# A change to a kernel

A Trainium2 kernel in raw Bass. Each change is traced through the code before it is run; then its result is given, and at the end why.

## The inputs

From the reference program:

~~~python
D_MODEL = 1024
BATCH = 1
SEQ = 1024
DEPTH = 2
N_MIXERS = 3
EPS = 1e-6
D_FF = 4 * D_MODEL
MLSTM_HEADS = 4
MLSTM_DV = D_MODEL // MLSTM_HEADS
MLSTM_DQK = MLSTM_DV // 2
MLSTM_CHUNK = 128
GATE_SOFTCAP = 15.0
MLSTM_QK = MLSTM_HEADS * MLSTM_DQK
MLSTM_IN = 2 * MLSTM_QK + 2 * D_MODEL + 2 * MLSTM_HEADS
DIFF_HEADS = 8
DIFF_DH = D_MODEL // (2 * DIFF_HEADS)
DIFF_DV = 2 * DIFF_DH
Q_BLOCK = 128
ROPE_THETA = 10000.0
SSD_INNER = 2 * D_MODEL
SSD_HEADDIM = 64
SSD_HEADS = SSD_INNER // SSD_HEADDIM
SSD_GROUPS = 8
SSD_STATE = 128
SSD_CONV = 4
SSD_CHUNK = 128
SSD_BC = SSD_GROUPS * SSD_STATE
SSD_CONV_DIM = SSD_INNER + 2 * SSD_BC
SSD_IN = SSD_INNER + SSD_CONV_DIM + SSD_HEADS
kernel_name = 'hybrid_mlstm_diffattn_ssd_trunk'
~~~

The reference program's inputs, by name, type and shape:

~~~text
x: float32 [1, 1024, 1024]
ln_mix: float32 [2, 1024]
ln_mlp: float32 [2, 1024]
w_up: float32 [2, 1024, 4096]
w_down: float32 [2, 4096, 1024]
ln_f: float32 [1024]
mlstm_w_in: float32 [1, 1024, 3080]
mlstm_b_gate: float32 [1, 8]
mlstm_norm: float32 [1, 1024]
mlstm_w_out: float32 [1, 1024, 1024]
diff_w_in: float32 [1, 1024, 3072]
diff_lam: float32 [1, 4, 64]
diff_norm: float32 [1, 128]
diff_w_out: float32 [1, 1024, 1024]
ssd_w_in: float32 [0, 1024, 6176]
ssd_conv_w: float32 [0, 4, 4096]
ssd_conv_b: float32 [0, 4096]
ssd_dt_bias: float32 [0, 32]
ssd_A_log: float32 [0, 32]
ssd_D: float32 [0, 32]
ssd_norm: float32 [0, 2048]
ssd_w_out: float32 [0, 2048, 1024]
~~~

## The kernel

This version passes the check below. Parts that the changes do not touch are left out, as marked.

~~~python
import math
import concourse.bass as bass
from concourse import mybir
from contextlib import ExitStack
import numpy as np
D = 1024
S = 1024
P = 128
NT = D // P
HALF = S // 2
NB = S // P
DFF = 4 * D
MH = 4
MV = D // MH
MQ = MV // 2
AH = 8
# ... lines 17 to 19 left out
PIECE = 2
# ... lines 21 to 34 left out
def rope_constants():
    dh = D // (2 * AH)
    inv = (np.float32(10000.0) ** (-np.arange(0, dh, 2, dtype=np.float32) / np.float32(dh))).astype(np.float32)
    ang = np.arange(S, dtype=np.float32)[None, :] * inv[:, None]
# ... lines 39 to 43 left out
        self.engine, self.sem, self.base, self.n = engine, sem, 0, 0
# ... lines 45 to 59 left out
def trunk(nc, x, ln_mix, ln_mlp, w_up, w_down, ln_f, m_w_in, m_b, m_norm, m_w_out,
# ... lines 61 to 68 left out
    EARLY = [NT - n for n in LATE]
    EARLY_AT = [[(1, 0), (1, 1), (2, 0), (2, 1), (3, 0), (3, 1), (4, 0), (4, 1), (5, 1), (6, 1)],
                [(1, 0), (1, 1), (2, 0), (2, 1), (3, 0), (3, 1), (4, 0), (4, 1), (5, 0), (5, 1), (6, 0), (7, 0)]]
# ... lines 72 to 78 stand in the diff
    def tokens(role):
        return 2 - role
    UNITS = 8
    STAGES = 7
    UP_A = ["a11", "a12u", "s", "s", "a21", "s", "a22u"]
    DOWN_A = ["a11", "s", "s", "a21", "s", "a22d", "a12d"]
# ... lines 85 to 119 left out
    def norm_at(e, half=1):
# ... lines 121 to 132 left out
    with ExitStack() as ctx:
        def sem(name):
            return ctx.enter_context(nc.semaphore(name))
        def sb(name, shape, dt=f32, stack=ctx):
            return stack.enter_context(nc.sbuf_tensor(name, shape, dt))
# ... lines 138 to 142 left out
        acc = sb("acc", [P, 2, HALF])
        with ExitStack() as s:
            a12d = sb("a12d", [P, 4, HALF], stack=s)
        relu = sb("relu", [P, 2, HALF])
        sq = sb("sq", [P, 2, HALF])
        ident = sb("ident", [P, P])
# ... lines 149 to 151 left out
        gains = sb("gains", [P, 6 * NT + 1])
# ... lines 153 to 177 left out
        def piece(t, d, half):
# ... lines 179 to 181 left out
        with ExitStack() as s:
# ... lines 183 to 190 left out
            rows_hl = sb("rows_hl", [P, S], f32r, stack=s)
            sel = sb("sel", [P, 2, P], f32r, stack=s)
            selc = sb("selc", [P, 64], stack=s)
        with ExitStack() as s:
            q_hi = sb("q_hi", [P, 2, S], f32r, stack=s)
            q_lo = sb("q_lo", [P, 2, S], f32r, stack=s)
            swap = sb("swap", [P, 2, S], stack=s)
            cosb = sb("cosb", [P, S], stack=s)
            sinb = sb("sinb", [P, S], stack=s)
            a_next = sb("a_next", [P, 3, S], stack=s)
            k_st = sb("k_st", [P, 2, S], f32r, stack=s)
            ee = sb("ee", [P, 2, S], stack=s)
# ... lines 203 to 205 left out
        def y_parts(layer):
            def part(which):
                def at(d, half):
                    return b_ring[2][:, which, 2 * d + half] if d < IN_RING[layer] else piece(one[which], d, half)
                return at
            return part(0), part(1)
        a11 = sb("a11", [P, 4, HALF])
# ... lines 213 to 216 left out
        RAW = {"a11": a11, "a12u": a12u, "a12d": a12d, "a21": a21, "a22u": a22u, "a22d": a22d, "s": s_blk}
# ... lines 218 to 223 left out
            return t.rearrange("p (k n) c -> p k (n c)", n=2)
        def h_block(i, role, q):
            half = tokens(role)
# ... lines 227 to 233 stand in the diff
        mv_cur, mk_cur, mq_cur = m_cur[:, 0:2], m_cur[:, 2], m_cur[:, 3]
        kw, em, pm, qs = (cb[:, 2 * j:2 * j + 2] for j in range(4))
        hnf = flat(hn[:, :, :])
# ... lines 237 to 239 left out
        g_li, g_nb = hnf[0:MH, 0:S], hnf[0:MH, S:2 * S]
        g_m = m_cur[0:MH, 0]
        g_out = m_cur[:, 1]
        gain = gains[:, 0:5 * NT].rearrange("p (e t) -> p e t", t=NT)
        ROW = [0, 2, 1, 3, 4]
        mgain = gains[:, 5 * NT:6 * NT]
        gain_rows = relu[0:6 * NT + 1, 1, 0:P]
        vtok = relu[:, :, :].rearrange("p a b -> p (a b)").rearrange("p (n d) -> p n d", d=P)
        o8 = sq[:, :, :].rearrange("p a b -> p (a b)").rearrange("p (n d) -> p n d", d=P)
        dps = ctx.enter_context(nc.psum_tensor("dps", [P, 2, HALF], f32))
        aps = ctx.enter_context(nc.psum_tensor("aps", [P, 4, HALF], f32))
        mps = ctx.enter_context(nc.psum_tensor("mps", [P, 2, HALF], f32))
        def x_bank(q):
            return aps[:, 2 * q:2 * q + 2]
        def z_bank(q):
# ... lines 255 to 261 stand in the diff
        x_ld = [sem(f"x_ld{d}") for d in range(NT)]
        w_ld = [sem("w_ld0"), sem("w_ld1")]
        w_split = sem("w_split")
        first_hi, second_hi = sem("first_hi"), sem("second_hi")
        const_ok = sem("const_ok")
        half_done = sem("half_done")
# ... lines 268 to 271 left out
        raw_ld = {n: sem(f"{n}_ld") for n in ("a11", "a12u", "a12d", "a21", "a22u", "a22d")}
# ... lines 273 to 284 left out
        xt_done, xt_copied = sem("xt_done"), sem("xt_copied")
        x_copied = sem("x_copied")
        sq_ready, sq_added, sq_summed = sem("sq_ready"), sem("sq_added"), sem("sq_summed")
# ... lines 288 to 292 left out
        dve_chain, act_chain, pool_chain = sem("dve_chain"), sem("act_chain"), sem("pool_chain")
# ... lines 294 to 318 left out
        def _(sp):
            def load_panel(g, slot, src):
                if g is not None:
                    sp.wait_ge(w_split, g - 2)
                sp.dma_start(w_raw[:, slot], src).then_inc(w_ld[slot], 16)
# ... lines 324 to 332 left out
            for j in range(2):
                sp.dma_start(gbias[32 * j:32 * j + MH, 0:1],
                             m_b[0, MH * j:MH * (j + 1)].rearrange("(p t) -> p t", t=1)).then_inc(const_ld, 16)
            sp.dma_start(lam[:, :, :], a_lam[0].partition_broadcast(P)).then_inc(const_ld, 16)
# ... lines 337 to 347 left out
            def load_tables():
                sp.wait_ge(hs_done, half_stage(0, UNITS - 1, 4, 1))
                sp.dma_start(cosb[:, :], cos_t).then_inc(cs_ld, 16)
                sp.dma_start(sinb[:, :], sin_t).then_inc(cs_ld, 16)
# ... lines 352 to 442 left out
            def load_a(name, src):
                sp.dma_start(RAW[name][:, :, :], src).then_inc(raw_ld[name], 16)
# ... lines 445 to 456 left out
            def mlp_loads(layer):
                if layer == 0:
                    sp.wait_ge(y_out, 4 * MH)
                else:
                    sp.wait_ge(oy_out, 2 * AH)
# ... lines 462 to 522 left out
        def _(pool):
            nc.gpsimd.memset(w_raw[:, 0], 0.0).then_inc(const_ok, 1)
            nc.gpsimd.memset(ident[:, :], 0.0).then_inc(pool_chain, 1)
# ... lines 526 to 529 left out
            nc.gpsimd.affine_select(out=ident[:, :], in_=ident[:, :], compare_op=ALU.not_equal,
# ... lines 531 to 539 left out
            def low_part(g, slot, high, value):
                pool.wait_ge(high, value)
                for t in range(0, NT, PIECE):
                    last = nc.gpsimd.tensor_tensor(w_lo[:, slot, t:t + PIECE], w_raw[:, slot, t:t + PIECE],
                                                   w_hi[:, slot, t:t + PIECE].bitcast(f32), ALU.subtract)
                last.then_inc(w_split, 1)
                elsewhere[0] += 1
            def split(g, slot, use, first=False, piece=NT, free=None, to=None):
                hi, lo = (w_hi[:, slot], w_lo[:, slot]) if to is None else to
                pool.wait_ge(w_ld[slot], 16 * use)
                if not first:
                    pool.wait_ge(half_done, 2 * (g - 1) if free is None else free)
                cuts = [slice(t, t + piece) for t in range(0, NT, piece)]
                for cut in cuts:
                    last = nc.gpsimd.tensor_tensor(hi[:, cut], w_raw[:, slot, cut],
                                                   ones[:, :].unsqueeze(1).broadcast_to([P, piece, P]), ALU.mult)
                last.then_inc(pool_chain, 1)
                pool.wait_ge(pool_chain, 4 + g - elsewhere[0])
                for cut in cuts:
# ... lines 559 to 565 stand in the diff
                    split(start + 2 * i, 1, i + (start + 1) // 2)
                    split(start + 1 + 2 * i, 0, i + (start + 1) // 2)
            def split_early(layer, start, end):
                hi, lo = y_parts(layer)
                if start > 0:
                    pool.wait_ge(half_done, 2 * G_OUT[layer])
                    if layer == 1:
                        pool.wait_ge(on_ready, AH - 1)
                elif layer == 0:
                    pool.wait_ge(p_ready, 8 * (MH - 1))
                else:
                    pool.wait_ge(rot_ready, 2 * AH)
                for t in range(start, end):
# ... lines 579 to 582 left out
                    for half in range(2):
                        cuts = [slice(c, c + PIECE * P) for c in range(0, HALF, PIECE * P)]
                        if layer == 1 and t >= BY_ACT:
                            pool.wait_ge(y_act_hi, 2 * (t - BY_ACT) + half + 1)
                        else:
                            for cut in cuts:
                                y = h[:, t, half * HALF + cut.start:half * HALF + cut.stop]
                                last = nc.gpsimd.tensor_tensor(
                                    piece(hi, t, half)[:, cut].rearrange("p (b c) -> p b c", c=P),
                                    y.rearrange("p (b c) -> p b c", c=P),
                                    ones[:, :].unsqueeze(1).broadcast_to([P, PIECE, P]), ALU.mult)
                            last.then_inc(y_early_hi, 1)
                            pool.wait_ge(y_early_hi, early_at(layer, t, half))
                        for cut in cuts:
                            y = h[:, t, half * HALF + cut.start:half * HALF + cut.stop]
                            last = nc.gpsimd.tensor_tensor(piece(lo, t, half)[:, cut], y,
                                                           piece(hi, t, half)[:, cut].bitcast(f32), ALU.subtract)
                        last.then_inc(y_early, 1)
            def rotate(hd, j):
                x, partner = a_next[:, j], swap[:, j]
                pool.wait_ge(swapped[j], 64 * hd + 64)
                cuts = [slice(c, c + PIECE * P) for c in range(0, S, PIECE * P)]
# ... lines 605 to 612 left out
            def rotate_first(j):
                x, partner = a_next[:, j], swap[:, j]
                for half in range(2):
                    pool.wait_ge([first_swapped, swapped][half][j], 64)
                    done = first_rot if half == 0 else pool_rot
                    cuts = [slice(c, c + PIECE * P) for c in range(half * HALF, (half + 1) * HALF, PIECE * P)]
# ... lines 619 to 637 left out
            def a_sums(layer, unit):
# ... lines 639 to 643 left out
                for q in range(2):
                    pool.wait_ge(a_ready, half_stage(layer, unit - 1, 4 if up else 5, q))
                    nc.gpsimd.tensor_tensor(half_of(s_blk, q), half_of(a21, q), half_of(RAW[a22], q),
                                            ALU.add).then_inc(a_added, 1)
                pool.wait_ge(raw_ld["a11"], loaded_at(layer, unit))
# ... lines 649 to 668 left out
            for layer in range(2):
# ... lines 670 to 685 left out
                if layer == 0:
                    elsewhere[0] += 4
                    pool.wait_ge(cs_ld, 32)
# ... lines 689 to 696 left out
        def _(pe):
# ... lines 698 to 732 left out
            def sum_squares(e, to=mps):
                pe.wait_ge(act_ready, 16 * (e + 1))
                sum_half(0, to)
                sum_half(1, to).then_inc(ss_done, 1)
# ... lines 737 to 768 left out
            UP_OUT = ["x", "z", "z", "x", "x", "z", "x"]
            DOWN_OUT = ["x", "z", "x", "x", "z", "x", "z"]
# ... lines 771 to 806 left out
            def half_product(layer, unit, s, q, hook=None, first=None):
# ... lines 808 to 810 left out
                to = (x_bank if (UP_OUT if up else DOWN_OUT)[s] == "x" else z_bank)(q)
# ... lines 812 to 814 left out
                for n in range(2):
# ... lines 816 to 829 left out
                    if first is not None and n == 0:
                        last.then_inc(first, 1)
# ... lines 832 to 885 left out
            def second_tiles(layer, half, start, end):
                g, (hi, lo) = G_OUT[layer] + 1, y_parts(layer)
                slot, to = g % 2, aps[:, SECOND[layer][half]]
                if half == start == 0:
                    pe.wait_ge(w_split, g)
                for k in range(start, end):
                    rh, rl = piece(hi, k, half), piece(lo, k, half)
                    nc.tensor.matmul(to, w_hi[:, slot, k], rh, start=(k == 0), stop=False)
                    nc.tensor.matmul(to, w_lo[:, slot, k], rh, start=False, stop=False)
                    last = nc.tensor.matmul(to, w_hi[:, slot, k], rl, start=False, stop=(k == NT - 1))
# ... lines 896 to 910 left out
            def sum_pair(p):
                pe.wait_ge(sq_added, p + 1)
                for j in range(NB):
                    first = p == 0 and j == 0
                    last = nc.tensor.matmul(mps[:, 0, j:j + 1], squares_of(2 * p)[:, j // 4, (j % 4) * P:(j % 4 + 1) * P],
                                            ones[:, 0:1], start=first, stop=True, skip_group_check=not first)
                last.then_inc(ss_done if p == NT // 2 - 1 else sq_summed, 1)
            pe.wait_ge(const_ok, 4)
            for s in range(NT + 2):
                if s < NT:
                    d, b = s, 2 * (s % 2)
                    if d >= 2:
                        pe.wait_ge(xt_copied, d - 1)
                        pe.wait_ge(x_copied, d - 1)
                    pe.wait_ge(x_ld[d], 16)
# ... lines 926 to 934 stand in the diff
                if s >= 2:
                    d, to, both = s - 2, slice(0, 32 + MH), slice(0, 96 + MH)
                    if d == 0:
                        pe.wait_ge(gate_split, 1)
                    for half in range(2):
                        pe.wait_ge(act_ready, 2 * d + half + 1)
                        rh, rl = (piece(v, d, half) for v in one)
                        if d > 0:
                            nc.tensor.matmul(dps[to, half], w_hi[:, 0, d, to], rl, start=False, stop=False)
                        last = nc.tensor.matmul(dps[both, half], w_hi[:, 0, d, both], rh, start=(d == 0),
                                                stop=(d == NT - 1))
                        if d == 0:
# ... lines 947 to 954 stand in the diff
                pe.wait_ge(gate_act, 2)
                for c in range(NB):
                    last = nc.tensor.transpose(aps[:, c // 4, (c % 4) * P:(c % 4 + 1) * P],
                                               g_out[:, c * P:(c + 1) * P], ident[:, :])
# ... lines 959 to 966 left out
            def mlstm_chunks(hd, inputs, feed, early=lambda s, half: None):
                keys, vals, queries = inputs
                pe.wait_ge(nm_ready, hd + 1)
                for s in range(NB + 1):
                    if s < NB:
                        c, n, b = s, 8 * hd + s, s % 2
                        tok = slice(c * P, (c + 1) * P)
# ... lines 974 to 976 left out
                        nc.tensor.transpose(aps[:, b, 0:P], keys[:, tok], ident[:, :])
                        for j in range(2):
                            nc.tensor.transpose(aps[:, b, (1 + j) * P:(2 + j) * P], vals[:, j, tok], ident[:, :])
# ... lines 980 to 1048 left out
            def scores(hd, m, first=False):
# ... lines 1050 to 1053 left out
                for c in range(2):
# ... lines 1055 to 1057 left out
                    for o in range(0, w, HALF):
                        e = max(min(w, o + HALF), o + 2 * P)
                        to = aps[:, 2 * c + o // HALF, 0:e - o]
# ... lines 1061 to 1148 left out
            def last_rows(half):
                pe.wait_ge(on_ready, AH + half)
# ... lines 1151 to 1162 left out
            attention_rest(AH - 1, lambda n: None, last_fill)
# ... lines 1164 to 1166 left out
            pe.wait_ge(exp_done, 2 * 8 * AH)
# ... lines 1168 to 1177 left out
            def last_sums(squares, first=False):
                for j in range(4):
                    last = nc.tensor.matmul(aps[:, 1, 4 + j:5 + j], squares[:, j * P:(j + 1) * P], ones[:, 0:1],
                                            start=(first and j == 0), stop=True,
                                            skip_group_check=not (first and j == 0))
# ... lines 1183 to 1185 left out
            last_sums(acc[:, 1], first=True)
            pe.wait_ge(last_square, 2)
            last_sums(a11[:, 1]).then_inc(ss_done, 1)
# ... lines 1189 to 1192 left out
                out_block(n)
        @block.scalar
        def _(act):
# ... lines 1196 to 1202 stand in the diff
                act.dma_start(w_raw[:, 0, :, 32 * j:32 * j + MH],
                              m_w_in[0][:, gcol0 + MH * j:gcol0 + MH * (j + 1)]
                              .rearrange("(t p) n -> p t n", p=P)).then_inc(gate_ld, 16)
            act.wait_ge(const_ok, 2)
            nc.scalar.activation(small[:, 0, 1:2], ident[:, 0:1], ACT.Square)
            act.wait_ge(gain_ready, 1)
            def emit(e, d, half, n, ready, value):
                cut = slice(half * HALF, (half + 1) * HALF)
                act.wait_ge(ready, value)
                act.wait_ge(act_ready, n - 1)
                src = h[:, d, cut]
                last = nc.scalar.activation(sq[:, half], src, ACT.Square)
                if half == tokens(1):
                    last = nc.scalar.activation(b_ring[d // 4][:, 0, d % 4], src, ACT.Copy,
# ... lines 1217 to 1219 left out
            def second_high_part(layer):
# ... lines 1221 to 1223 left out
                nc.scalar.activation(w_hi[:, 0], w_raw[:, 0], ACT.Copy).then_inc(second_hi, 1)
            def split_y(layer, between=None):
                for half in range(2):
                    if half == 1 and between is not None:
                        between()
                    if layer == 0:
                        act.wait_ge(y_out, 4 * (MH - 1) + 2 * (half + 1))
                    else:
                        act.wait_ge(oy_out, 2 * (AH - 1) + half + 1)
                    for t in range(EARLY[layer], NT):
                        cut = slice(half * HALF, (half + 1) * HALF)
                        nc.scalar.activation(piece(one[0], t, half), h[:, t, cut], ACT.Copy).then_inc(ysplit, 1)
# ... lines 1236 to 1244 left out
            def a_split(layer, unit, j):
# ... lines 1246 to 1257 left out
                elif name == "a11":
                    act.wait_ge(raw_ld["a11"], loaded_at(layer, unit))
# ... lines 1260 to 1265 left out
                nc.scalar.activation(kt_view(A_HI[a % 3]), half_of(RAW[name], q), ACT.Copy).then_inc(a_hi, 1)
            def b_split(layer, unit, s, q):
# ... lines 1268 to 1272 left out
                to = tiles_of(b_ring[g % 3][:, 0], q)
# ... lines 1274 to 1288 left out
                else:
# ... lines 1290 to 1298 left out
                    src = [h11, h11, h11, h12, h22, h11, h21][s]
# ... lines 1300 to 1307 left out
            def copy_out(layer, unit, s, q):
                act.wait_ge(hs_done, half_stage(layer, unit, s, q))
                if s == 0:
                    nc.scalar.activation(tiles_of(h11, q), x_bank(q), ACT.Copy).then_inc(p1_read, 1)
                elif s == 2:
                    nc.scalar.activation(tiles_of(h22, q), z_bank(q), ACT.Copy).then_inc(p5_read, 1)
                elif s == 3:
                    nc.scalar.activation(tiles_of(h12, q), x_bank(q), ACT.Copy).then_inc(u2_read, 1)
# ... lines 1316 to 1322 left out
            def last_emit(layer, n):
# ... lines 1324 to 1334 left out
                if e == 4:
                    to = h[:, d, cut]
                else:
                    to = piece(one[0], d, half)
# ... lines 1339 to 1413 left out
            def first_high_part(n):
# ... lines 1415 to 1420 left out
                nc.scalar.activation(w_hi[:, g % 2], w_raw[:, g % 2], ACT.Copy).then_inc(first_hi, 1)
# ... lines 1422 to 1431 left out
            def out_half(n, j):
# ... lines 1433 to 1436 left out
                nc.scalar.activation(fout[:, n, j * HALF:(j + 1) * HALF], out_bank(n, j), ACT.Copy,
                                     scale=rstd[:, n:n + 1]).then_inc(f_out[j], 1)
            def last_square_of(n):
                act.wait_ge(last_add, n + 1)
                act.wait_ge(act_ready, 16 * 4 + 13 + n)
                nc.scalar.activation(a11[:, n], h[:, 2 + n, HALF:S], ACT.Square).then_inc(last_square, 1)
            def last_scale_of(n):
                nc.scalar.activation(h[:, 2 + n, HALF:S], h[:, 2 + n, HALF:S], ACT.Copy,
                                     scale=gain[:, ROW[4], 2 + n:3 + n]).then_inc(emit_hi, 1)
            def mlp(layer):
# ... lines 1447 to 1464 stand in the diff
            act.wait_ge(z_ready, 3)
            ch.link(nc.scalar.activation(g_ti, g_z[0:MH], ACT.Tanh, scale=1.0 / CAP, bias=gbias[0:MH, 1:2]))
            ch.link(nc.scalar.activation(g_tf, g_z[32:32 + MH], ACT.Tanh, scale=1.0 / CAP,
# ... lines 1468 to 1470 left out
            nc.scalar.activation(g_li, g_ti, ACT.Copy, scale=CAP).then_inc(gate_act, 1)
# ... lines 1472 to 1477 left out
            nc.scalar.activation(rows_hl[32:32 + MH], rows[32:32 + MH], ACT.Copy)
            nc.scalar.activation(rows_hl[0:MH], g_m, ACT.Copy, scale=-1.0).then_inc(gate_act, 1)
            act.wait_ge(gates_ready, 1)
            def mlstm_core(hd):
# ... lines 1482 to 1485 left out
                for s in range(NB + 1):
                    if s < NB:
# ... lines 1488 to 1491 left out
                        if c < NB - 1:
                            nc.scalar.activation(kw[:, b], aps[:, b, 0:P], ACT.Copy, scale=cols[:, 2, c, ds(hd, 1)])
                        nc.scalar.activation(vt[:, b, 0:MV], aps[:, b, P:3 * P], ACT.Copy).then_inc(v_ready, 1)
# ... lines 1495 to 1504 left out
            def mlstm_last():
# ... lines 1506 to 1515 left out
                for s in range(NB + 1):
                    if s < NB:
# ... lines 1518 to 1523 left out
                        nc.scalar.activation(vt[:, b, 0:MV], aps[:, b, P:3 * P], ACT.Copy).then_inc(v_ready, 1)
# ... lines 1525 to 1536 left out
            def last_sigmoid():
                act.wait_ge(evac, 2 * G_OUT[0])
                nc.scalar.activation(mo[:, 1, HALF:S], mo[:, 1, HALF:S], ACT.Sigmoid).then_inc(sig_ready, 1)
# ... lines 1540 to 1549 left out
            def split_q(hd, c):
                if c == 0:
                    act.wait_ge(rot_ready, 2 * hd + 1)
                nc.scalar.activation(q_hi[MAP[c], c], a_next[MAP[c], 0], ACT.Copy).then_inc(qk_hi, 1)
            def split_k(hd):
                act.wait_ge(rot_ready, 2 * hd + 2)
                for c in range(2):
                    nc.scalar.activation(k_st[MAP[c], c], a_next[MAP[c], 1], ACT.Copy).then_inc(qk_hi, 1)
# ... lines 1558 to 1573 left out
            def step(hd, s, more=False, follows=True):
                m, n = s - 1, 8 * hd + s - 1
                for t in range(BATCHES[m]):
# ... lines 1577 to 1581 left out
                    nc.scalar.activation(at[:, 3 * t:3 * t + k],
                                         mps[:, u % 2, 0:k * P].rearrange("p (n d) -> p n d", d=P),
                                         ACT.Copy).then_inc(t_out, 1)
# ... lines 1585 to 1593 left out
                nc.scalar.activation(o8[:, m], mps[:, 0, 3 * P:4 * P], ACT.Copy,
                                     scale=small[:, 11, m:m + 1])
                nc.scalar.activation(acc[:, m % 2, 0:P], mps[:, 0, 3 * P:4 * P], ACT.Square,
# ... lines 1597 to 1600 left out
            def early_highs(t):
                act.wait_ge(oy_out, 2 * (t + 1))
                if t < IN_RING[1]:
                    act.wait_ge(rot_ready, 2 * AH)
                else:
                    act.wait_ge(half_done, 2 * G_OUT[1])
                hi, _ = y_parts(1)
                for half in range(2):
                    nc.scalar.activation(piece(hi, t, half), h[:, t, half * HALF:(half + 1) * HALF],
                                         ACT.Copy).then_inc(y_act_hi, 1)
            def attention_core(hd, more, between=lambda: None, behind=lambda s: None):
                for s in range(2, NB + 1):
                    step(hd, s, more)
                    behind(s)
                if more:
                    between()
                    attention_start(hd + 1)
                    step(hd + 1, 1)
            for c in range(2):
                split_q(0, c)
            split_k(0)
            attention_start(0)
# ... lines 1623 to 1629 stand in the diff
            emissions(3, G_OUT[1])
            mlp(1)
            out_half(1, 1)
# ... lines 1633 to 1642 left out
        def _(dve):
            ch = Chain(dve, dve_chain)
            def emit(e, d, half, n):
                cut = slice(half * HALF, (half + 1) * HALF)
                dve.wait_ge(emit_hi, n + 1)
                if e == 0:
                    nc.vector.scalar_tensor_tensor(piece(one[1], d, half), h[:, d, cut], gain[:, ROW[e], d:d + 1],
                                                   piece(one[0], d, half).bitcast(f32), ALU.mult,
                                                   ALU.subtract).then_inc(act_ready, 1)
                    return
                nc.vector.tensor_tensor(acc[:, half], acc[:, half], sq[:, half], ALU.add).then_inc(act_ready, 1)
# ... lines 1654 to 1658 left out
            def rsqrt_seed(v, y):
                ch.link(nc.vector.tensor_scalar(y.bitcast(i32), v.bitcast(i32), -0.5,
                                                float(0x5F3759DF - 0x400000 - 0x80000000), ALU.mult, ALU.add))
            def rsqrt_step(v, y, t):
                ch.link(nc.vector.tensor_tensor(t, v, y, ALU.mult))
                ch.link(nc.vector.tensor_tensor(t, t, y, ALU.mult))
                return nc.vector.scalar_tensor_tensor(y, t, -1.5, y, ALU.add, ALU.mult)
# ... lines 1666 to 1694 left out
            def add_h(g, d, half, done=None, bank=None):
                cut = slice(half * HALF, (half + 1) * HALF)
                dve.wait_ge(half_done, 2 * g + half + 1 if done is None else done)
                nc.vector.tensor_tensor(h[:, d, cut], h[:, d, cut], dps[:, half] if bank is None else bank,
                                        ALU.add).then_inc(evac, 1)
# ... lines 1700 to 1742 left out
            def b_rest(layer, unit, s, q):
# ... lines 1744 to 1754 left out
                else:
                    src = (a22d if s == 4 else h21) if unit == 0 else [h11, h11, h11, h12, h22, h11, h21][s]
# ... lines 1757 to 1792 left out
            def early_sum(layer, unit, which, q):
# ... lines 1794 to 1802 left out
                elif which == "s3":
                    dve.wait_ge(raw_ld["a11"], loaded_at(layer, unit))
# ... lines 1805 to 1818 left out
            def up_add(layer, unit, s, q):
                dve.wait_ge(hs_done, half_stage(layer, unit, s, q))
                n = read_at(layer, unit, q)
                if s == 1:
                    dve.wait_ge(p1_read, n)
                    t = tiles_of(h11, q)
                    nc.vector.tensor_tensor(t, t, z_bank(q), ALU.add).then_inc(p2_read, 1)
                elif s == 4:
                    dve.wait_ge(p5_read, n)
                    t = tiles_of(h22, q)
                    nc.vector.tensor_tensor(t, t, x_bank(q), ALU.add).then_inc(u3_read, 1)
                elif s == 5:
                    dve.wait_ge(u2_read, n)
                    t = tiles_of(h12, q)
                    nc.vector.tensor_tensor(t, t, z_bank(q), ALU.add).then_inc(p3_read, 1)
# ... lines 1834 to 1851 left out
            def down_add(layer, unit, s, q):
# ... lines 1853 to 1855 left out
                src = (x_bank if s in (0, 2, 3, 5) else z_bank)(q)
                to = h_block(i, role, q)
                nc.vector.tensor_tensor(to, to, src, ALU.add).then_inc(read, 1)
# ... lines 1859 to 1861 left out
            def mlp_rstd(layer):
                dve.wait_ge(bc_done, norm_at(2 * layer + 1))
                ch.link(nc.vector.tensor_copy(rstd_bc[:, :, :], mps[:, 0:2]))
                nc.vector.memset(acc[:, :, :], 0.0).then_inc(bc_read, 1)
# ... lines 1866 to 1975 left out
            def last_emit(layer, n):
# ... lines 1977 to 1979 left out
                cut = slice(half * HALF, (half + 1) * HALF)
# ... lines 1981 to 1983 left out
                add = nc.vector.tensor_tensor(acc[:, half], acc[:, half], a11[:, n % 2], ALU.add)
                if e == 4:
                    add.then_inc(act_ready, 1)
                else:
                    nc.vector.scalar_tensor_tensor(piece(one[1], d, half), h[:, d, cut], gain[:, ROW[e], d:d + 1],
                                                   piece(one[0], d, half).bitcast(f32), ALU.mult,
# ... lines 1990 to 1996 left out
                for c in range(4):
                    up(layer, c)
                    down(layer, c)
# ... lines 2000 to 2013 stand in the diff
                    ch.link(nc.vector.tensor_copy(w_hi[:, 0, :, 0:64], w_raw[:, 0, :, 0:64]))
                    nc.vector.tensor_tensor(w_hi[:, 0, :, 64:96 + MH], w_raw[:, 0, :, used],
                                            w_hi[:, 0, :, used].bitcast(f32), ALU.subtract).then_inc(gate_split, 1)
                    dve.wait_ge(gain_ready, 1)
# ... lines 2018 to 2025 stand in the diff
                ch.link(nc.vector.tensor_copy(z, dps[0:32 + MH, half]))
                nc.vector.tensor_tensor(z, z, dps[64:96 + MH, half], ALU.add).then_inc(evac, 1)
            dve.wait_ge(evac, 2)
# ... lines 2029 to 2039 left out
            dve.wait_ge(const_ld, 16 * 3)
# ... lines 2041 to 2046 left out
            nc.vector.tensor_reduce(lamc[:, 2:4], pairs.rearrange("p (a b) -> p a b", a=2),
                                    AX.X, ALU.add).then_inc(lam_sums, 1)
            nc.vector.tensor_scalar(again[:, 0:1], gains[:, 6 * NT:6 * NT + 1], 1.0 - LAM_INIT, None, ALU.mult)
            nc.vector.memset(g_out, 0.0)
            nc.vector.memset(rows_hl[:, :].bitcast(f32), 0.0)
            nc.vector.tensor_tensor(selc[:, :], ident[:, 0:64], ident[:, 64:128], ALU.add)
# ... lines 2053 to 2056 left out
            chunk = [slice(c * P, (c + 1) * P) for c in range(NB)]
# ... lines 2058 to 2110 left out
            def mlstm_core(hd, feed):
# ... lines 2112 to 2116 left out
                for s in range(NB + 1):
# ... lines 2118 to 2128 left out
                    if s >= 1:
                        c, n, b = s - 1, 8 * hd + s - 1, (s - 1) % 2
                        dve.wait_ge(n_done, n + 1)
                        if c == 0:
                            nc.vector.tensor_copy(st[:, 1], mps[:, 0, 0:MV + 1]).then_inc(st_ready, 1)
                        elif c < NB - 1:
                            dve.wait_ge(st_ready, (NB - 1) * hd + c)
                            nc.vector.scalar_tensor_tensor(st[:, 1 - b], st[:, b],
                                                           sc[:, c // 4, (c % 4 + 1) * P - 1:(c % 4 + 1) * P],
                                                           mps[:, 0, 0:MV + 1], ALU.mult,
                                                           ALU.add).then_inc(st_ready, 1)
# ... lines 2140 to 2200 left out
            def mlstm_last():
# ... lines 2202 to 2206 left out
                for s in range(NB):
# ... lines 2208 to 2216 left out
                    if s >= 1:
                        c, n, b = s - 1, 8 * hd + s - 1, (s - 1) % 2
                        dve.wait_ge(n_done, n + 1)
                        if c == 0:
                            nc.vector.tensor_copy(st[:, 1], mps[:, 0, 0:MV + 1]).then_inc(st_ready, 1)
                        else:
                            dve.wait_ge(st_ready, (NB - 1) * hd + c)
                            nc.vector.scalar_tensor_tensor(st[:, 1 - b], st[:, b],
                                                           sc[:, c // 4, (c % 4 + 1) * P - 1:(c % 4 + 1) * P],
                                                           mps[:, 0, 0:MV + 1], ALU.mult,
                                                           ALU.add).then_inc(st_ready, 1)
# ... lines 2228 to 2246 left out
                dve.wait_ge(first_reloaded, 16 * IN_RING[0])
# ... lines 2248 to 2286 left out
            def combine(hd, m):
# ... lines 2288 to 2293 left out
                nc.vector.scalar_tensor_tensor(ee[:, 0, 0:w], ee[:, 1, 0:w], small[:, 1, m:m + 1],
                                               ee[:, 0, 0:w], ALU.mult, ALU.add).then_inc(comb_ready, 1)
            def head_root(hd):
                dve.wait_ge(o_out, 8 * hd + 8)
                v, t = scratch(aps[:, 1], 0)
                ch.link(nc.vector.tensor_scalar(v, small[:, 3], 0.5 / (D // AH), 0.5 * EPS, ALU.mult, ALU.add))
                ch.link(rsqrt_of_twice(v, small[:, 2], t))
# ... lines 2301 to 2314 left out
            def attention_rest(hd, feed, plan=FEED_AT, between=lambda: None):
                for s in range(2, NB):
                    mask_and_max(hd, s)
                    if s == 2:
                        between()
# ... lines 2320 to 2325 left out
            norm_half(2, 1, mps)
# ... lines 2327 to 2339 left out
            def one_head(hd, total=FEED, plan=FEED_AT, last=False):
                feed = head_feed(hd, total)
                feed.at = STARTED
                attention_rest(hd, feed, plan)
                split_q(hd + 1)
# ... lines 2345 to 2352 stand in the diff
                    head_root(hd)
                head_scale()
                combine(hd + 1, 0)
# ... lines 2356 to 2361 left out
            with dve.Fori(0, AH - 2) as hd:
# ... lines 2363 to 2365 left out
            ch.straight(start + PER_HEAD * (AH - 2))
            one_head(AH - 2, FEED_LAST, FEED_LAST_AT, last=True)
            def last_root(half):
                cut = slice(4 * half, 4 * half + 4)
                v, t = scratch(aps[:, 1 + 2 * half], 0, 4)
                return v, small[:, 2, cut], t
            def last_root_start(half):
                v, y, t = last_root(half)
                dve.wait_ge(o_out, 8 * (AH - 1) + 4 * half + 4)
                ch.link(nc.vector.tensor_scalar(v, small[:, 3, 4 * half:4 * half + 4], 0.5 / (D // AH), 0.5 * EPS,
                                                ALU.mult, ALU.add))
# ... lines 2377 to 2381 left out
            def last_out(half):
                dve.wait_ge(oy_done, AH + half)
                nc.vector.tensor_scalar(h[:, AH - 1, half * HALF:(half + 1) * HALF], aps[:, 1 + 2 * half],
                                        again[:, 0:1], None, ALU.mult).then_inc(oy_out, 1)
            attention_rest(AH - 1, lambda n: None, between=lambda: head_out(AH - 2))
# ... lines 2387 to 2394 left out
            dve.wait_ge(oy_out, 2 * (AH - 1) + 1)
# ... lines 2396 to 2399 left out
            dve.wait_ge(first_reloaded, 16 * sum(IN_RING))
# ... lines 2401 to 2403 left out
            dve.wait_ge(oy_out, 2 * AH)
# ... lines 2405 to 2407 left out
            def last_piece_add(n):
# ... lines 2409 to 2412 left out
                nc.vector.tensor_tensor(h[:, 2 + n, HALF:S], h[:, 2 + n, HALF:S], z_bank(1)[:, n],
                                        ALU.add).then_inc(last_add, 1)
# ... lines 2415 to 2424 left out
            nc.vector.tensor_tensor(acc[:, 1], acc[:, 1], a11[:, 0], ALU.add).then_inc(act_ready, 1)
# ... lines 2426 to 2445 left out
~~~

## The check

Each version is built for the chip and then run in the instruction-level simulator with its race detector on. The run must end, and the outputs must be finite and agree with the reference within bounds. A version can fail by a data race, a semaphore race, a deadlock, NaN or inf, wrong values, a read of memory that it has not written, or a refusal by the build. The simulator fills memory that was never written with NaN and refuses most reads of bytes that still belong to an earlier tile.

## Change 1, to the kernel above

~~~diff
--- before.py
+++ after.py
@@ -72,7 +72,7 @@
     SECOND = [[2, 3], [0, 2]]
     LENT = [4, 5]
     IN_RING = [2, 2]
-    BY_ACT = 1
+    BY_ACT = 0
     HID_OUT = [0, 2 * LATE[0]]
     def early_at(layer, t, half):
         return 2 * EARLY[0] * layer + 2 * t + half + 1
@@ -227,7 +227,9 @@
             t = 4 * (i - 1) + 2 * q
             return h[:, t:t + 2, half * HALF:(half + 1) * HALF]
         def squares_of(d):
-            return sq if d % 2 == 1 else (relu if d % 4 == 0 else acc)
+            if d % 2 == 1:
+                return [sq, relu, sq, acc][d // 2]
+            return [a11[:, 0:2], acc, a11[:, 2:4], a11[:, 0:2]][d // 2]
         def flat(t):
             return t.rearrange("p a b -> p (a b)")
         sc, gate_in, rows = sq, relu, flat(acc[:, :, :])
@@ -255,7 +257,7 @@
             return (dps if q == 0 else mps)[:, 0:2]
         def out_bank(n, j):
             return [aps[:, 2 * j], dps[:, j], mps[:, j]][n % 2 if n < 4 else (n - 2) % 3]
-        gain_ld, const_ld, cs_ld = sem("gain_ld"), sem("const_ld"), sem("cs_ld")
+        mix_ld, gain_ld, const_ld, cs_ld = sem("mix_ld"), sem("gain_ld"), sem("const_ld"), sem("cs_ld")
         gain_done, gain_ready = sem("gain_done"), sem("gain_ready")
         gate_split, z_ready = sem("gate_split"), sem("z_ready")
         gate_ld = sem("gate_ld")
@@ -559,7 +561,7 @@
                     last = nc.gpsimd.tensor_tensor(lo[:, cut], w_raw[:, slot, cut],
                                                    hi[:, cut].bitcast(f32), ALU.subtract)
                 last.then_inc(w_split, 1)
-            split(1, 1, 1, first=True, piece=PIECE)
+            split(1, 1, 1, first=True, piece=1)
             split(2, 0, 1)
             def pairs(start, end):
                 with pool.Fori(0, (end - start) // 2) as i:
@@ -926,9 +928,15 @@
                     for n in range(NB):
                         last = nc.tensor.transpose(aps[:, b + n // 4, (n % 4) * P:(n % 4 + 1) * P],
                                                    x_tok[:, n, d * P:(d + 1) * P], ident[:, :])
-                    last.then_inc(xt_done, 1)
-                if s == 0:
-                    pe.wait_ge(gain_ld, 16 * 5)
+                        if n % 4 == 3:
+                            last.then_inc(xt_done, 1)
+                        if s == 0 and n == 3:
+                            pe.wait_ge(mix_ld, 16)
+                            nc.tensor.transpose(mps[:, 1, 0:2 * NT], gain_rows[0:2 * NT],
+                                                ident[0:2 * NT, 0:2 * NT]).then_inc(gain_done, 1)
+                if s == 2:
+                    pe.wait_ge(gain_ld, 16 * 4)
+                    pe.wait_ge(gain_ready, 1)
                     n_rows = 6 * NT + 1
                     nc.tensor.transpose(mps[:, 1, 0:n_rows], gain_rows,
                                         ident[0:n_rows, 0:n_rows]).then_inc(gain_done, 1)
@@ -947,8 +955,9 @@
                             nc.tensor.matmul(dps[to, half], w_hi[:, 0, d, to], rl, start=False, stop=False)
                         if d == NT - 1:
                             last.then_inc(half_done, 1)
-                    if s % 2 == 1:
-                        sum_pair((s - 3) // 2)
+                    if s % 2 == 0 and s >= 4:
+                        sum_pair((s - 4) // 2)
+            sum_pair(NT // 2 - 1)
             half_panel(G_MIX[0], G_MIX[0] % 2, 0, *one, hooks={3: lambda: broadcast_rstd(0)})
             half_panel(G_MIX[0], G_MIX[0] % 2, 1, *one)
             def gate_transposes():
@@ -1196,7 +1205,7 @@
             for row, src in ((0, ln_mix), (2 * NT, ln_mlp), (4 * NT, ln_f), (5 * NT, m_norm), (6 * NT, a_norm)):
                 src = src.rearrange("(t p) -> t p", p=P) if len(src.shape) == 1 else src.rearrange(
                     "e (t p) -> (e t) p", p=P)
-                act.dma_start(gain_rows[row:row + src.shape[0]], src).then_inc(gain_ld, 16)
+                act.dma_start(gain_rows[row:row + src.shape[0]], src).then_inc(mix_ld if row == 0 else gain_ld, 16)
             gcol0 = 2 * MH * MQ + 2 * D
             act.wait_ge(const_ok, 1)
             for j in range(2):
@@ -1447,18 +1456,25 @@
                 for c in range(4):
                     up(layer, c)
                     down(layer, c)
+            cuts = [slice(0, HALF), slice(HALF, S)]
+            def second_copy(d):
+                act.wait_ge(xt_done, 2 * d + 2)
+                nc.scalar.activation(h[:, d, cuts[1]], aps[:, 2 * (d % 2) + 1], ACT.Copy).then_inc(x_copied, 1)
             for d in range(NT):
-                cuts = [slice(0, HALF), slice(HALF, S)]
-                act.wait_ge(xt_done, d + 1)
-                nc.scalar.activation(h[:, d, cuts[1]], aps[:, 2 * (d % 2) + 1], ACT.Copy).then_inc(x_copied, 1)
+                if d > 0:
+                    second_copy(d)
                 for half in range(2):
                     act.wait_ge([xt_copied, x_copied][half], d + 1)
                     nc.scalar.activation(piece(one[0], d, half), h[:, d, cuts[half]], ACT.Copy,
                                          scale=gain[:, ROW[0], d:d + 1]).then_inc(emit_hi, 1)
-                if d % 2 == 1 and d >= 3:
-                    act.wait_ge(sq_added, d // 2)
-                elif d % 2 == 0 and d >= 4:
-                    act.wait_ge(sq_summed, d // 2 - 1)
+                    if d == half == 0:
+                        second_copy(d)
+                if d == 3:
+                    act.wait_ge(gain_ready, 2)
+                elif d == 5:
+                    act.wait_ge(sq_added, 1)
+                elif d >= 6:
+                    act.wait_ge(sq_summed, d - 5)
                 for half in range(2):
                     last = nc.scalar.activation(squares_of(d)[:, half], h[:, d, cuts[half]], ACT.Square)
                 last.then_inc(sq_ready, 1)
@@ -1623,7 +1639,7 @@
             step(0, 1, follows=False)
             with act.Fori(0, AH - 2) as hd:
                 attention_core(hd, True)
-            attention_core(AH - 2, True, between=lambda: early_highs(1))
+            attention_core(AH - 2, True, between=lambda: [early_highs(t) for t in range(IN_RING[1])])
             early_highs(2)
             attention_core(AH - 1, False, behind=lambda s: early_highs(s + 1) if s + 1 < EARLY[1] else second_high_part(1) if s == 6 else None)
             split_y(1)
@@ -2000,14 +2016,17 @@
             def add_squares(p):
                 dve.wait_ge(sq_ready, 2 * p + 2)
                 to = squares_of(2 * p)
-                nc.vector.tensor_tensor(to[:, :, :], to[:, :, :], sq[:, :, :], ALU.add).then_inc(sq_added, 1)
+                nc.vector.tensor_tensor(to[:, :, :], to[:, :, :], squares_of(2 * p + 1)[:, :, :],
+                                        ALU.add).then_inc(sq_added, 1)
+            def first_copy(d):
+                dve.wait_ge(xt_done, 2 * d + 1)
+                nc.vector.tensor_copy(h[:, d, 0:HALF], aps[:, 2 * (d % 2)]).then_inc(xt_copied, 1)
             for s in range(NT + 1):
-                if s < NT:
-                    dve.wait_ge(xt_done, s + 1)
-                    nc.vector.tensor_copy(h[:, s, 0:HALF], aps[:, 2 * (s % 2)]).then_inc(xt_copied, 1)
+                if s < NT and (s % 2 == 0 or s == 1):
+                    first_copy(s)
                 if s == 0:
                     dve.wait_ge(gain_done, 1)
-                    nc.vector.tensor_copy(gains[:, :], mps[:, 1, 0:6 * NT + 1]).then_inc(gain_ready, 1)
+                    nc.vector.tensor_copy(gains[:, 0:2 * NT], mps[:, 1, 0:2 * NT]).then_inc(gain_ready, 1)
                 if s == 1:
                     used = slice(0, 32 + MH)
                     dve.wait_ge(gate_ld, 32)
@@ -2018,8 +2037,14 @@
                 if s >= 1:
                     for half in range(2):
                         emit(0, s - 1, half, 2 * (s - 1) + half)
-                if s >= 2 and s % 2 == 0:
-                    add_squares(s // 2 - 1)
+                if s in (2, 4, 6):
+                    first_copy(s + 1)
+                if s == 2:
+                    dve.wait_ge(gain_done, 2)
+                    nc.vector.tensor_copy(gains[:, 2 * NT:6 * NT + 1],
+                                          mps[:, 1, 2 * NT:6 * NT + 1]).then_inc(gain_ready, 1)
+                if s in (3, 5, 7, 8):
+                    add_squares((s - 2) // 2)
             for half in range(2):
                 z = g_z[0:32 + MH, half * HALF:(half + 1) * HALF]
                 dve.wait_ge(half_done, half + 1)
@@ -2345,8 +2370,8 @@
                 feed(sum(plan[NB][1:]))
                 split_k(hd + 1)
                 if last:
+                    head_root(hd)
                     feed(FEED)
-                    head_root(hd)
                     mask_and_max(hd + 1, 0)
                 else:
                     mask_and_max(hd + 1, 0)
~~~

### Trace

1. Hunks, in order.
- `BY_ACT = 0`: at layer 1, piece t=0's high part moves from Pool to ACT (b_ring[2], `y_act_hi`, `y_early_hi`).
- `squares_of`: odd d gives sq, relu, sq, acc; even d gives a11[:,0:2], acc, a11[:,2:4], a11[:,0:2].
- New semaphore `mix_ld`.
- Pool `split(1,…, piece=1)`.
- PE: `xt_done` twice per d; two gain transposes into mps[:,1]; `sum_pair` at s=4, 6, 8 and after the loop.
- ACT gain DMAs: row 0 to `mix_ld`, four to `gain_ld`.
- ACT loop: `second_copy`, with new waits before the squares.
- ACT: `early_highs(0)` and `early_highs(1)` in `between`.
- DVE: `first_copy`, two gain copies, `add_squares` at s=3, 5, 7, 8.
- DVE, `last` branch: `head_root(hd)` before `feed(FEED)`.

2. `BY_ACT`. Pool's wait is `y_act_hi, 2 * (t - BY_ACT) + half + 1`: t=0 needs 1, 2; t=1 needs 3, 4; t=2 needs 5, 6. ACT emits t=0, 1 in `between`, then `early_highs(2)`, so the numbering matches. Does ACT write b_ring[2] too soon? `if t < IN_RING[1]: act.wait_ge(rot_ready, 2 * AH)` is the wait Pool itself has in `split_early(1, 0, …)`. h[:,0] is covered by `oy_out` ≥ 2. At layer 1 `y_early_hi` now gets no increment; its printed wait sits in the branch that no longer runs there.

3. Square buffers, by ACT's writes.
- d=0 writes a11[:,0:2]; d=1 sq; d=2 acc.
- d=3 writes relu, whose half 1 holds `gain_rows`. Does a DMA or PE still use it? `gain_ready` ≥ 2 follows the second transpose, which waited for all five loads. Closed.
- d=4 writes a11[:,2:4], fresh.
- d=5 rewrites sq: `sq_added` ≥ 1 means pair 0 has read d=1.
- d=6 rewrites a11[:,0:2]: `sq_summed, d - 5` = 1 means PE has read pair 0's sum.
- d=7 rewrites acc: `sq_summed` ≥ 2 means pair 1's sum, held in acc, was read.

Pair 3 adds acc into a11[:,0:2], and PE reads that.

4. Is a11 free in the prologue? It is allocated after two closed ExitStacks, so it lies over their space. The first stack's leading tensors and the home of x_tok are left out. Among the printed users that could lie there, `memset(g_out, 0.0)` and `memset(rows_hl…)` come on DVE after `dve.wait_ge(evac, 2)`. Those evacuations waited on `half_done`, which PE raises at d=7 (s=9), after `sum_pair(2)` at s=8. That covers a11[:,2:4]. For a11[:,0:2], read by `sum_pair(3)`, the order with later writers depends on unseen lines around 2029–2039. SP's own a11 load for layer 0 waits for `y_out`. No printed line shows a conflict; this remains a residual risk.

5. Gains. PE s=0 raises `xt_done` to 1 at n=3, waits `mix_ld` 16 and transposes relu[0:16,1,0:128] into mps[:,1,0:16]; ident[0:16,0:16] fits. DVE passes `first_copy(0)` (`xt_done` ≥ 1), then `gain_done` 1, and copies 16 columns. ROW[0] = 0 means layer-0 emission uses columns 0–7, already written. At s=2 PE waits `gain_ld` 64 (four DMAs of 16) and `gain_ready` 1, so DVE's read of that bank has ended before the second transpose writes it. DVE then copies columns 16–48 after `gain_done` 2. The sums use mps[:,0], another bank, so no collision there.

6. Transposes split by bank. `xt_done` for d is 2d+1 for bank b and 2d+2 for bank b+1. At d=0 DVE reads aps bank 0 while PE writes bank 1; the Trainium skill's PSUM page makes collisions a matter of bank and quadrant, so these are distinct. Bank reuse at d=2 waits `xt_copied` 1 and `x_copied` 1. The same page says MATMULs start and complete in program order, so an increment on n=3 covers n=0..3.

7. DVE `first_copy` coverage: s=0→0, 1→1, 2→2 and 3, 4→4 and 5, 6→6 and 7. All eight occur in order, so `xt_copied` stays a valid index.

8. Could the loops lock?
- ACT at d=0 emits half 0 after `xt_copied` 1, copies half 1 at `xt_done` 2, then emits half 1 after `x_copied` 1.
- DVE s=1 raises `gate_split`, emits d=0; PE s=2 consumes them.
- DVE s=2: copy 2 (`xt_done` 5), emit d=1, then copy 3 needs `xt_done` 7. PE s=3 needs copies 2, 2, done, and act_ready 1, 2 from DVE s=1.
- DVE s=3: emit d=2, `add_squares(0)` at `sq_ready` 2. PE s=4 ends with `sum_pair(0)`, satisfied.
- DVE s=4: copy 5 needs `xt_done` 11, after PE's `sum_pair(0)` and act_ready 5, 6 (DVE s=3). Met.
- DVE s=5 adds pair 1. DVE s=6: copy 7 needs PE past `sum_pair(1)` and act_ready 9, 10 from s=5. Met.
- DVE s=7 emits d=6; ACT got past d=5 with `sq_added` 1. It adds pair 2 on `sq_ready` 6.
- DVE s=8: ACT d=7 needs `sq_summed` 2 from PE s=6. `sq_ready` 8 follows, then `sum_pair(3)` raises `ss_done`.

No cycle.

9. `piece=1` in Pool: eight cuts of [P,1,P], with ones broadcast to the same shape. The high pass still raises `pool_chain` once and the low pass `w_split` once, so `4 + g - elsewhere[0]` is unchanged.

10. `head_root(hd)` before `feed(FEED)`. Does `o_out` ≥ 8·hd+8 need the later feed items? PE's fill schedule and FEED_LAST_AT are left out. In the ordinary branch `head_root` also runs after only `feed(sum(plan[NB][1:]))`, though with `mask_and_max(hd+1,0)` in front; the last branch already ran it before that mask, so the mask is not required there. Scratch is aps[:,1]; `scores` for m=0 uses 2c + o // HALF with o=0, banks 0 and 2. ACT's `between` comes after step(hd, NB), so `early_highs` cannot hold back that `o_out`. Whether the last plan's fills stall PE sooner cannot be told from printed lines.

11. Operands: `squares_of` now sometimes returns a view of shape [P,2,HALF], and each use (`[:, :, :]`, `[:, half]`, `[:, j // 4, …]`) suits it. The element type stays fp32.

12. Weighing. Every printed count closes and no certain fault appears. The riskiest new access is the reuse of a11[:,0:2] at d=6, closed by `act.wait_ge(sq_summed, d - 5)`; the unseen overlay of a11 and the moved `head_root` keep some doubt. The forecast is a pass.

Verdict before the run: it passes the check (chance of passing: 75 in 100).

### Result

The version passed the check.

## Why change 1 passed

A near version failed with a data race:

~~~text
RaceCondition: Single-core race (core 0)
WRITE(relu) without proper synchronization with prior op READ(relu) which is DVE instruction #32, but this WRITE is only synchronized with DVE instructions through #30.
Prior Instruction I-13892 : DVE TensorTensor wait:S[sq_ready]>=8 out=[dt.float32@a11_set:[[2048, 128], [1, 1024]]] in=[dt.float32@a11_set:[[2048, 128], [1, 1024]], dt.float32@relu_set:[[1024, 128], [1, 1024]]] op=AluOpType.add  update:S[sq_added]++1
Current Instruction I-13894 : DVE TensorCopy wait:S[half_done]>=1 out=[dt.float32@relu_set:[[1024, 36], [1, 512]]] in=[dt.float32@dps_set:[[1024, 36], [1, 512]]]  update:S[dve_chain]++1
~~~

From that version to this one:

~~~diff
--- before.py
+++ after.py
@@ -229,5 +229,5 @@
         def squares_of(d):
             if d % 2 == 1:
-                return [sq, relu][d // 2 % 2]
+                return [sq, relu, sq, acc][d // 2]
             return [a11[:, 0:2], acc, a11[:, 2:4], a11[:, 0:2]][d // 2]
         def flat(t):
@@ -1472,8 +1472,8 @@
                 if d == 3:
                     act.wait_ge(gain_ready, 2)
-                elif d % 2 == 1 and d >= 5:
-                    act.wait_ge(sq_added, d // 2 - 1)
-                elif d == 6:
-                    act.wait_ge(sq_summed, 1)
+                elif d == 5:
+                    act.wait_ge(sq_added, 1)
+                elif d >= 6:
+                    act.wait_ge(sq_summed, d - 5)
                 for half in range(2):
                     last = nc.scalar.activation(squares_of(d)[:, half], h[:, d, cuts[half]], ACT.Square)
~~~

The weakest place is the reuse of `relu`. After its loop DVE copies `dps` into `z`; the message puts that copy in `relu`, starting on `half_done` ≥ 1. The producing matmul for d=7, half 0 had waited `act_ready` 15, so the wait covers DVE work only up to the emission of that half. On DVE, the other half's emission and `add_squares(3)` come next; this likely explains "through #30" against the add at #32. PE runs `sum_pair(3)` after the loop, after raising `half_done`.

In the near version `[sq, relu][d // 2 % 2]` gave `relu` for d=7, so that uncovered add read `relu`. Now `[sq, relu, sq, acc][d // 2]` gives `acc` for d=7. `relu` is used only at d=3 and read by `add_squares(1)`; `sum_pair(1)` at s=6 waits `sq_added` ≥ 2, and PE raises `half_done` at s=9, so the read is ordered before the copy.

Using `acc` at d=7 needs pair 1's sum there to be consumed first: `act.wait_ge(sq_summed, d - 5)` gives 2, reached by `sum_pair(1)`. The rule applied: same-engine order without a wait or an explicit drain does not cover a DVE write after a DVE read.

The trace in hindsight. The forecast was right. Step 3 decided most of it: its per-d table shows d=7 in `acc`, guarded by `sq_summed` ≥ 2. The trace asked who used `relu` before the d=3 write but never who writes it after the add, so the gate copy behind `half_done` was missed; step 12 named `a11[:,0:2]` as riskiest instead. Step 8 leaves out the `gain_ready` ≥ 2 wait on ACT at d=3, which DVE meets at s=2. Steps 4 and 10 rested on left-out lines: where a11 lies and who writes it next, and the fill plan before `head_root`. The pass settles both doubts for the simulator; the chip is not run.

To carry over. When a change moves scratch data into a borrowed buffer, check that buffer's next writer as well as its previous user: work out exactly which instruction of the same engine its wait covers, since here a DVE wait stopped just short of the last read.
